# A change to a kernel

A Trainium2 kernel in Tile. Each change is traced through the code before it is run; then its result is given, and at the end why.

## The inputs

From the reference program:

~~~python
D_MODEL = 1024
BATCH = 1
SEQ = 256
DEPTH = 2
DEC_BATCH = 8
DEC_SEQ = 1
PAST_LEN = 1024
PAGE_SIZE = 128
N_A_LAYERS = DEPTH // 2
N_B_LAYERS = DEPTH - N_A_LAYERS
SSM_GROUP = 16
N_SSM_GROUPS = D_MODEL // SSM_GROUP
SSM_STATE = 64
DT_MIN = 1e-3
DT_MAX = 1e-1
DIL_WINDOWS = (128, 512, 2048)
DIL_RATES = (1, 4, 16)
N_DIL = 3
HEADS_PER_GROUP = 8
HEAD_DIM = 64
ATTN_WIDTH = HEADS_PER_GROUP * HEAD_DIM
D_FF = 2816
EPS = 1e-6
NEG = -1e30
kernel_name = 'yoco_s5_dilated_alibi_macaron'
~~~

The reference program's inputs, by name, type and shape:

~~~text
x_prompt: float32 [1, 256, 1024]
x_sample: float32 [8, 1, 1024]
state_ssm_re: float32 [1, 8, 64, 64]
state_ssm_im: float32 [1, 8, 64, 64]
cache_kv_w128: float32 [8, 128, 2, 8, 64]
cache_kv_w512: float32 [8, 512, 2, 8, 64]
cache_kv_w2048: float32 [8, 1024, 2, 8, 64]
norm_ffn1: float32 [2, 1024]
ffn1_w_in: float32 [2, 1024, 5632]
ffn1_w_out: float32 [2, 2816, 1024]
norm_mix: float32 [2, 1024]
norm_ffn2: float32 [2, 1024]
ffn2_w_in: float32 [2, 1024, 5632]
ffn2_w_out: float32 [2, 2816, 1024]
norm_kv: float32 [1024]
norm_final: float32 [1024]
ssm_log_dt: float32 [1, 64]
ssm_lambda_re: float32 [1, 64, 64]
ssm_lambda_im: float32 [1, 64, 64]
ssm_b_re: float32 [1, 64, 64, 16]
ssm_b_im: float32 [1, 64, 64, 16]
ssm_c_re: float32 [1, 64, 16, 64]
ssm_c_im: float32 [1, 64, 16, 64]
ssm_d: float32 [1, 64, 16]
glu_w: float32 [1, 1024, 2048]
glu_b: float32 [1, 2048]
attn_w_q: float32 [1, 1024, 1536]
attn_w_kv: float32 [1024, 3072]
attn_w_o: float32 [1, 512, 1024]
~~~

## The kernel

This version passes the check below. Parts that the changes do not touch are left out, as marked.

~~~python
import math
import numpy as np
import concourse.bass as bass
from concourse import mybir
F32 = mybir.dt.float32
F32R = mybir.dt.float32r
I32 = mybir.dt.int32
AF = mybir.ActivationFunctionType
ALU = mybir.AluOpType
AX = mybir.AxisListType
PSUM = bass.MemoryType.PSUM
P = 128
KC = 8
NPR = 256
NS = 8
N = NPR + NS
HC = 22
GP = 32
EPS = 1e-6
DIL = (1, 4, 16)
NCACHE = (128, 128, 64)
NKEY = (129, 129, 65)
THIRDS = ((0, 8), (8, 15), (15, 22))
KVQ = (('k', 0), ('q', 0), ('k', 1), ('q', 1), ('q', 2), ('k', 2), ('k', 3), ('q', 3), ('v', 0), ('v', 1), ('v', 2), ('v', 3))
PARTS = ((5.5, 'scores', 0, 1), (5.5, 'sample_q', 0), (6, 'scores', 0, 0), (6.5, 'probs', 0, 0), (7.5, 'norms', 0, 0),
# ... lines 26 to 45 left out
WO = 3
POOL_LOWS = (2, 3, 5, 6, 7, 8, 9, 12, 14, 17, 22, 23, 25, 28, 29, 30, 31, 33, 36, 37, 39, 40, 42)
PARAM_STEPS = 12
WARM0 = 12
NBLK = 4 * (2 * HC * KC + HC * KC) + 16 * KC + 12 * KC + 24 * KC + 8 * 4
def weight_plan():
    plan = []
    def ffn(which, layer):
        for a, b in THIRDS:
            for i in range(a, b):
                for c in (i, HC + i):
                    plan.append((which + "_w_in", layer, [(k, c) for k in range(KC)]))
            for o in range(KC):
                plan.append((which + "_w_out", layer, [(k, o) for k in range(a, b)]))
# ... lines 60 to 75 left out
class Program:
    def __init__(self, tc, I, O):
        self.tc, self.nc, self.I, self.O = tc, tc.nc, I, O
# ... lines 79 to 93 left out
    def name(self, s):
        self.uid += 1
        return f"{s}_{self.uid}"
    def T(self, pool, shape, tag, dt=F32, bufs=1):
        return pool.tile(list(shape), dt, tag=tag, name=self.name(tag), bufs=bufs)
    def bank(self, tag):
        return self.ps.tile([P, 512], F32, tag=tag, bufs=self.psb[tag], name=self.name(tag))
    def ts(self, out, a, s1, op0, s2=None, op1=None, eng=None):
        e = eng or self.nc.vector
        if op1 is None:
            e.tensor_scalar(out=out, in0=a, scalar1=s1, scalar2=None, op0=op0)
        else:
            e.tensor_scalar(out=out, in0=a, scalar1=s1, scalar2=s2, op0=op0, op1=op1)
    def stt(self, out, a, s, b, op0, op1):
        self.nc.vector.scalar_tensor_tensor(out=out, in0=a, scalar=s, in1=b, op0=op0, op1=op1)
    def tt(self, out, a, b, op, eng=None):
        (eng or self.nc.vector).tensor_tensor(out=out, in0=a, in1=b, op=op)
    def mul(self, out, a, b, eng=None):
        self.tt(out, a, b, ALU.mult, eng)
    def add(self, out, a, b, eng=None):
        self.tt(out, a, b, ALU.add, eng)
    def sub(self, out, a, b, eng=None):
        self.tt(out, a, b, ALU.subtract, eng)
    def load(self):
        n = len(self.raws)
        if n == len(self.plan):
            return
        m = len(self.plan[n][2])
        raw = self.T(self.wp, [P, 1024], "wraw", bufs=3)
        src = self.I["w"][self.woff * P * P:(self.woff + m) * P * P]
        self.nc.sync.dma_start(raw[:, :m * P], src.rearrange("(p f) -> p f", p=P))
        self.woff += m
        self.raws.append(raw)
# ... lines 127 to 141 left out
    def low(self, n=None):
        while self.todo and (n is None or n > 0):
            self.sub(*self.todo.pop(0), eng=self.nc.gpsimd if self.lows in self.pool_lows else None)
            self.load()
            self.lows += 1
            n = None if n is None else n - 1
    def slab(self, name, layer, blocks, ahead=0):
        n = self.used
        assert self.plan[n] == (name, layer, blocks), (self.plan[n], name, layer, blocks)
        self.used += 1
        self.low(n + 1 - self.lows - ahead)
        return self.conv[n]
    def mm3(self, out, blk, act, first, last):
        nc = self.nc
        wh, wl = blk
        ah, al = act
        nc.tensor.matmul(out, wh, ah, start=first, stop=False)
        nc.tensor.matmul(out, wh, al, start=False, stop=False)
        nc.tensor.matmul(out, wl, ah, start=False, stop=last)
    def block(self, name, layer, c, acts, k0=0, tag="mm"):
        w = self.slab(name, layer, [(k0 + k, c) for k in range(len(acts))])
        pt = self.bank(tag)
        for k, a in enumerate(acts):
            self.mm3(pt[:, :N], w[k], a, k == 0, k == len(acts) - 1)
        self.high()
        return pt
    def pair(self, specs, acts, tag="mm", between=None, at=0):
        n = len(acts)
        mm = self.nc.tensor.matmul
        ws = [self.slab(name, layer, [(k0 + k, c) for k in range(n)], i) for i, (name, layer, c, k0) in enumerate(specs)]
        pts = [self.bank(tag)[:, :N] for _ in specs]
        for pt, w in zip(pts, ws):
            for k in range(n - 1):
                mm(pt, w[k][0], acts[k][0], start=(k == 0), stop=False)
                mm(pt, w[k][0], acts[k][1], start=False, stop=False)
        for pt, w in zip(pts, ws):
            for k in range(n - 1):
                mm(pt, w[k][1], acts[k][0], start=False, stop=False)
                if between is not None and pt is pts[at // 8] and k == at % 8:
                    between()
            self.mm3(pt, w[n - 1], acts[n - 1], False, True)
            self.high()
        return pts
    def flush(self):
        for fn in self.due:
            fn()
        self.due = []
# ... lines 189 to 214 left out
    def rsqrt(self, r, v, n, mid=None):
        m = n // 2
        cut = (slice(0, m), slice(m, n))
        a = self.T(self.wk, [P, n], "t1", bufs=2)
        b = self.T(self.wk, [P, n], "t2", bufs=2)
        def both(fn):
            for c in cut:
                fn(r[:, c], v[:, c], a[:, c], b[:, c])
# ... lines 223 to 232 left out
    def stat(self):
        pt = self.bank("aux")
        n = len(self.ss)
        for i, x in enumerate(self.ss):
            w = self.ones if x.dtype == F32R else self.ones.bitcast(F32)
            self.nc.tensor.matmul(pt[:, :N], w, x, start=(i == 0), stop=(i == n - 1))
        return pt
    def total(self):
        ss, sq = self.ss
        self.stt(ss, ss, KC * EPS, sq, ALU.add, ALU.add)
        self.ss = [ss]
    def parts(self):
        ss, sq = self.ss
        hi = self.T(self.wk, [P, N], "t1", F32R, bufs=2)
        lo = self.T(self.wk, [P, N], "t2", F32R, bufs=2)
        self.stt(hi, ss, KC * EPS, sq, ALU.add, ALU.add)
        self.total()
        self.sub(lo, ss, hi.bitcast(F32))
        self.ss = [hi, lo]
    def norm(self, tag="r", pool=None, pt=None, mid=None):
        if pt is None:
            pt = self.stat()
        r = self.T(pool or self.wk, [P, N], tag)
        self.rsqrt(r, pt[:, :N], N, mid)
        return r
    def hg(self, c, which, tag="hg"):
        g = self.gains[:, which, c:c + 1]
        return self.split(self.act, f"{tag}{c}", self.h[c], g)
    def ffn(self, which, layer, hg, post, norm, filler=iter(()), hurry=False):
        nc = self.nc
        win, wout = which + "_w_in", which + "_w_out"
        r = None
        for third, (a, b) in enumerate(THIRDS):
            hid = []
            for i in range(a, b):
                t1 = self.T(self.wk, [P, N], "t1", bufs=2) if r is not None else None
                if i == 0:
                    pts = []
                    self.parts()
                    if not hurry:
                        self.low()
                    pa, pb = self.pair([(win, layer, i, 0), (win, layer, HC + i, 0)], hg,
                                       between=None if hurry else lambda: pts.append(self.stat()), at=10)
                    if hurry:
                        pre = [self.block(win, layer, 1, hg, tag="aux")]
                        pts.append(self.stat())
                        pre.append(self.block(win, layer, HC + 1, hg, tag="aux"))
                    r = norm(pt=pts[0], mid=lambda: self.low(1))
                    t1 = self.T(self.wk, [P, N], "t1", bufs=2)
                    self.mul(t1, pa[:, :N], r)
                    nc.scalar.activation(t1, t1, AF.Silu)
                    self.low()
                    next(filler, None)
                else:
                    tag = "aux" if i == 1 else "mm"
                    pa = pre[0] if hurry and i == 1 else self.block(win, layer, i, hg, tag=tag)
                    self.mul(t1, pa[:, :N], r)
                    nc.scalar.activation(t1, t1, AF.Silu)
                    self.low()
                    next(filler, None)
                    pb = pre[1] if hurry and i == 1 else self.block(win, layer, HC + i, hg, tag=tag)
                t2 = self.T(self.wk, [P, N], "t2", bufs=2)
                self.mul(t2, pb[:, :N], r)
                self.mul(t2, t2, t1)
                hid.append(self.split(self.act, f"hid{i - a}", t2, mid=self.low if i < b - 1 else None))
                self.low()
                next(filler, None)
            for o in range(KC):
                if o == 0:
                    pts = self.pair([(wout, layer, k, a) for k in range(2)], hid)
                elif o > 1:
                    pts = [None, self.block(wout, layer, o, hid, k0=a)]
                if o == 0:
                    pt = pts[0]
                else:
                    pt = pts[1]
                self.stt(self.h[o], pt[:, :N], 0.5, self.h[o], ALU.mult, ALU.add)
                if third == 2:
                    self.flush()
                    post(o)
                if o == KC - 1:
                    self.flush()
                if o < KC - 1 or third < 2 or not hurry:
                    self.low()
                next(filler, None)
    def build(self):
        tc, nc, I = self.tc, self.nc, self.I
        self.psb = {"mm": 4, "aux": 4}
        with (
            tc.tile_pool(name="const", bufs=1) as self.cp,
            tc.tile_pool(name="weights", bufs=1) as self.wp,
            tc.tile_pool(name="acts", bufs=1) as self.act,
            tc.tile_pool(name="work", bufs=1) as self.wk,
            tc.tile_pool(name="ps", bufs=1, space=PSUM) as self.ps,
            tc.manual_schedule(),
        ):
            nc.scalar.preload_act_table(AF.Silu)
            self.gains = self.cp.tile([P, 8, KC], F32, name="gains")
            self.hx = [self.act.tile([P, KC // 2, N], F32, name=f"h{k}") for k in range(2)]
            self.h = [self.hx[c // 4][:, c % 4] for c in range(KC)]
            def load_x(c):
                nc.sync.dma_start(self.hx[c // 4][:, c % 4:c % 4 + 2], I["x"][:, c:c + 2])
            self.ones = self.cp.tile([P, P], F32R, name="ones")
            t = self.T(self.wk, [P, P], "t1", bufs=2)
            nc.vector.memset(t, 1.0 / (P * KC))
            nc.vector.tensor_copy(self.ones, t)
            self.ident = self.cp.tile([P, P], F32, name="ident")
            with tc.tile_pool(name="s5", bufs=1) as self.s5:
                self.prm = self.s5.tile([P, 3, GP], F32, name="prm")
                load_x(0)
                nc.sync.dma_start(self.gains, I["gains"])
                load_x(2)
                self.load()
                load_x(4)
                load_x(6)
                self.load()
                nc.sync.dma_start(self.prm, I["ssm"])
                self.load()
                self.s5_load()
                nc.sync.dma_start(self.ident, I["ident"])
                fill = self.s5_build()
                next(fill)
                hg = []
                self.ss = []
                warm = self.bank("aux")
                for _ in range(WARM0):
                    nc.tensor.matmul(warm[:, :P], self.ones.bitcast(F32), self.ones.bitcast(F32), start=True, stop=True)
                sq = [self.T(self.act, [P, N], f"hid{c}l") for c in range(KC)]
                def square(c):
                    nc.scalar.activation(sq[c], self.h[c], AF.Square)
                def add(a, b):
                    self.add(sq[a], sq[a], sq[b])
                for c in range(KC):
                    hg.append(self.hg(c, 0))
                    self.flush()
                    if c == 3:
                        square(0)
                        self.high()
                square(1)
                self.high()
                self.low(2)
                square(2)
                square(3)
                self.high()
                add(0, 1)
                add(2, 3)
                self.low()
                for c in range(4, 8):
                    square(c)
                add(0, 2)
                add(4, 5)
                add(4, 6)
                add(0, 4)
                self.ss = [sq[0], sq[7]]
                def post(o):
                    self.square(o)
                    if o in (2, 3):
                        self.s5_up(o - 2)
                self.ffn("ffn1", 0, hg, post, self.norm, fill, True)
                for _ in fill:
                    pass
                hg = self.s5_mixer()
            nxt, kvt = [], []
            with tc.tile_pool(name="kvp", bufs=1) as self.kv:
                def post(o):
                    self.square(o)
                    nxt.append(self.hg(o, 3))
                def fill():
                    for _ in range(4):
                        yield
                    for o in range(KC):
                        yield
                        kvt.append(self.split(self.kv, f"hkv{o}", self.h[o], self.gains[:, 4, o:o + 1]))
                        yield
                        self.flush()
                    while True:
                        yield
                        self.fetch(1)
                def norm(**k):
                    self.rkv = self.norm("rkv", self.kv, **k)
                    return self.rkv
                self.ffn("ffn2", 0, hg, post, self.norm)
                hg, nxt2 = nxt, []
                def post(o):
                    self.square(o)
                    nxt2.append(self.hg(o, 5))
                self.attn_load()
                self.ffn("ffn1", 1, hg, post, norm, fill())
                hg = self.attention(nxt2, kvt)
            def post(o):
                self.square(o)
                if o == 0:
                    self.ts(self.ss[0], self.ss[0], KC * EPS, ALU.add, eng=nc.gpsimd)
                nc.scalar.activation(self.h[o], self.h[o], AF.Copy, scale=self.gains[:, 7, o:o + 1])
            self.ffn("ffn2", 1, hg, post, self.norm)
            pt = self.stat()
            self.forms()
            r = self.norm(pt=pt)
            for c in range(KC):
                self.mul(self.h[c], self.h[c], r, nc.gpsimd if c in (2, 5) else None)
                if c % 2:
                    (nc.scalar if c % 4 > 1 else nc.sync).dma_start(self.O["y"][:, c - 1:c + 1],
                                                                    self.hx[c // 4][:, c % 4 - 1:c % 4 + 1])
    def forms(self):
        mm = self.nc.tensor.matmul
        ws = [w for slab in self.conv[-2:] for w, _ in slab][:8]
        x = self.slabs[-3]
        b = self.T(self.wk, [P, 264 + P], "t2", mybir.dt.bfloat16, bufs=2)
        self.nc.gpsimd.memset(b, 1.0)
        def group(n, m, w, a):
            z = self.bank("mm")
            for i in range(n):
                mm(z[:, :m], w(i), a, start=True, stop=True)
        any_ = lambda i: ws[i % len(ws)]
        group(8, 264, any_, x[:, 0:264])
        group(8, 256, any_, x[:, 0:256])
        group(8, 128, any_, x[:, 0:128])
        group(6, 512, any_, x[:, 0:512])
        group(8, 264, lambda i: ws[0], x[:, 0:264])
        group(8, 264, any_, x[:, 6:270])
        group(8, 264, lambda i: b[:, 264:], b[:, :264])
        group(8, 264, lambda i: any_(i)[0:64], x[0:64, 0:264])
        group(8, 64, any_, x[:, 0:64])
    def s5_load(self):
        nc, I, s5 = self.nc, self.I, self.s5
        self.G = [s5.tile([P, GP, 4, 32], F32, name=f"G{j}") for j in range(2)]
        self.Tm = s5.tile([P, GP, 4, 32], F32, name="Tm")
        self.glub = s5.tile([P, 16], F32, name="glub")
        nc.sync.dma_start(self.glub, I["glub"])
        self.s0 = s5.tile([P, 2, GP, NS], F32, name="s0")
        nc.sync.dma_start(self.s0, I["s0"])
        self.fins = s5.tile([P, 2, GP, NS], F32, name="fins")
        self.inj = [s5.tile([P, GP, P], F32, name=f"inj{j}") for j in range(2)]
        self.rot = [s5.tile([P, GP, 64], F32, name=f"rot{j}") for j in range(2)]
        self.fin = s5.tile([P, 2, GP], F32, name="fin")
        self.ap = [s5.tile([P, GP, 5], F32, name=f"ap{j}") for j in range(2)]
        self.mag4 = s5.tile([P, GP], F32, name="mag4")
        self.ur = [None] * KC
    def fma(self, out, a, s, b, op0, op1, eng):
        self.ts(out, a, s, op0, eng=eng)
        self.tt(out, out, b, op1, eng)
    def exp(self, out, x, tmp, e):
        a, b, c = tmp[:3]
        self.ts(a, x, -87.0, ALU.max, 88.0, ALU.min, e)
        self.ts(b, a, 1.4426950408889634, ALU.mult, 12582912.0, ALU.add, e)
        self.ts(b, b, -12582912.0, ALU.add, eng=e)
        self.fma(c, b, -0.693359375, a, ALU.mult, ALU.add, e)
        self.fma(a, b, 2.12194440e-4, c, ALU.mult, ALU.add, e)
        self.ts(c, a, 1.0 / 5040, ALU.mult, eng=e)
        for k in (1.0 / 720, 1.0 / 120, 1.0 / 24, 1.0 / 6, 0.5, 1.0):
            self.fma(c, c, k, a, ALU.add, ALU.mult, e)
        self.ts(c, c, 1.0, ALU.add, eng=e)
        self.ts(a.bitcast(I32), b, 127.0, ALU.add, 8388608.0, ALU.mult, e)
        self.mul(out, c, a, e)
    def wrap(self, y, x, shift, add, tmp, e):
        C1, C2, C3 = 6.28125, 1.93500518798828125e-3, 3.01991598195675e-7
        k, z = tmp
        self.ts(k, x, 1.0 / (2 * math.pi), ALU.mult, shift, ALU.add, e)
        self.ts(k, k, 12582912.0, ALU.add, eng=e)
        self.ts(k, k, -12582912.0, ALU.add, eng=e)
        self.fma(y, k, -C1, x, ALU.mult, ALU.add, e)
        self.fma(z, k, -C2, y, ALU.mult, ALU.add, e)
        self.fma(y, k, -C3, z, ALU.mult, ALU.add, e)
        if add:
            self.ts(y, y, add, ALU.add, eng=e)
        self.ts(y, y, -3.1415925, ALU.max, 3.1415925, ALU.min, e)
    def cmul(self, o, a, b, t, eng=None):
        self.mul(t[0], a[0], b[0], eng)
        self.mul(t[1], a[1], b[1], eng)
        self.sub(o[0], t[0], t[1], eng)
        self.mul(t[0], a[0], b[1], eng)
        self.mul(t[1], a[1], b[0], eng)
        self.add(o[1], t[0], t[1], eng)
    def s5_build(self):
        nc, I, s5 = self.nc, self.I, self.s5
        pg = nc.gpsimd
        sm = lambda n: s5.tile([P, GP], F32, name=self.name(n))
        li, lr, ldt = self.prm[:, 1], self.prm[:, 0], self.prm[:, 2]
        scr = self.T(s5, [P, 16, GP], "A")
        t = [scr[:, k] for k in range(3)]
        t2 = [scr[:, k] for k in range(10, 12)]
        ys = [scr[:, k] for k in range(12, 14)]
        dt, x, am, den = (scr[:, k] for k in range(3, 7))
        cc = [scr[:, 7 + k] for k in range(2)]
        mag = sm("mag")
        u = [sm("u") for _ in range(2)]
        nc.vector.memset(self.G[0], 0.0)
        pg.memset(self.G[1], 0.0)
        self.exp(dt, ldt, t, pg)
        self.mul(x, li, dt, pg)
        self.mul(den, lr, lr, pg)
        self.mul(t[0], li, li, pg)
        self.add(den, den, t[0], pg)
        self.wrap(ys[1], x, 0.0, 0.0, t2, pg)
        self.wrap(ys[0], x, 0.25, math.pi / 2, t2, pg)
        self.mul(x, lr, dt, pg)
        self.exp(mag, x, t, pg)
        yield
        nc.vector.reciprocal(den, den)
        for j in range(2):
            nc.scalar.activation(u[j], ys[j], AF.Sin)
        ap = self.ap
        for j in range(2):
            pg.memset(ap[j][:, :, 0], 1.0 - j)
            self.mul(ap[j][:, :, 1], mag, u[j], pg)
        self.ts(am, ap[0][:, :, 1], -1.0, ALU.add, eng=pg)
        for o, (y0, y1, op) in enumerate(((am, ap[1][:, :, 1], ALU.add), (ap[1][:, :, 1], am, ALU.subtract))):
            self.mul(t[0], y0, lr, pg)
            self.mul(t[1], y1, li, pg)
            self.tt(t[0], t[0], t[1], op, pg)
            self.mul(cc[o], t[0], den, pg)
        for k in (2, 3, 4):
            self.cmul([ap[j][:, :, k] for j in range(2)], [ap[j][:, :, k - 1] for j in range(2)],
                      [ap[j][:, :, 1] for j in range(2)], t, pg)
        qn = self.T(s5, [P, 2, 4, GP], "D0")
        tq = [self.T(s5, [P, 3, GP], f"P{j}") for j in range(2)]
        qr = self.T(s5, [P, 2, 4, GP], "dec")
        self.ccs = s5.tile([P, 2, GP], F32, name="ccs")
        self.cmul([qn[:, j, 1:4] for j in range(2)], [cc[j][:, None].to_broadcast([P, 3, GP]) for j in range(2)],
                  [ap[j][:, :, 1:4].rearrange("p g k -> p k g") for j in range(2)], tq, pg)
        for j in range(2):
            pg.tensor_copy(qn[:, j, 0], cc[j])
            pg.tensor_copy(self.ccs[:, j], cc[j])
        nap = s5.tile([P, GP, 5], F32, name="nap")
        self.ts(nap, ap[1], -1.0, ALU.mult, eng=pg)
        src = {}
        def fetch(c, *names):
            for n in names if c < KC else ():
                src[n] = self.T(s5, {"br": [P, 2, 4, 4, 16], "bc": [P, 4, 4, 16]}[n], n)
                nc.sync.dma_start(src[n], I[n][c])
        self.ts(self.glub, self.glub, 0.5, ALU.mult, eng=pg)
        fetch(0, "br", "bc")
        for _ in range(PARAM_STEPS):
            yield
        for q in range(4):
            for k in range(4):
                nc.scalar.copy(qr[32 * (3 - k):32 * (3 - k) + 32, :, q], qn[32 * q:32 * q + 32, :, k])
            yield
        e = [u, [sm("e") for _ in range(2)]]
        tp = [sm("tp") for _ in range(2)]
        for k in range(2):
            self.cmul(e[1], e[0], e[0], tp, pg)
            e = e[::-1]
        rot = self.rot
        for j in range(2):
            pg.memset(rot[j][:, :, 0], 1.0 - j)
        self.mul(t[0], mag, mag, pg)
        self.mul(self.mag4, t[0], t[0], pg)
        pg.memset(self.Tm, 0.0)
        def rotation():
            e_, m = e, 1
            while m < 64:
                n = min(GP, 256 // m)
                for g in range(0, GP, n):
                    gs = slice(g, g + n)
                    big = [self.T(s5, [P, 256], f"P{j}", bufs=1) for j in range(2)]
                    eb = [e_[0][j][:, gs, None].to_broadcast([P, n, m]) for j in range(2)]
                    self.cmul([rot[j][:, gs, m:2 * m] for j in range(2)], [rot[j][:, gs, 0:m] for j in range(2)], eb,
                              [b[:, :n * m].rearrange("p (a b) -> p a b", b=m) for b in big], pg)
                    if m > 2:
                        yield
                if m < 32:
                    self.cmul(e_[1], e_[0], e_[0], tp, pg)
                    e_ = e_[::-1]
                m *= 2
            big = [self.T(s5, [P, GP, NS], f"P{j}", bufs=1) for j in range(2)]
            ab = [ap[j][:, :, 1, None].to_broadcast([P, GP, NS]) for j in range(2)]
            self.cmul([self.fins[:, j] for j in range(2)], [self.s0[:, j] for j in range(2)], ab, big, pg)
            yield
        rots = rotation()
        bbz2 = [[self.T(s5, [P, 4, 32], f"B{i}{j}", bufs=1) for j in range(2)] for i in range(2)]
        g02 = [[self.T(s5, [P, 4, 32], f"C{i}{j}", bufs=1) for j in range(2)] for i in range(2)]
        ni = self.T(s5, [P, 4, 4, 32], "A", bufs=1)
        dd = s5.tile([P, KC, 32], F32, name="dd")
        nc.sync.dma_start(dd, I["dd"])
        for z in (*bbz2[0], *bbz2[1], *g02[0], *g02[1], ni):
            pg.memset(z, 0.0)
        hv = ((slice(0, 64), slice(0, 16)), (slice(64, 128), slice(16, 32)))
        def matrices(c):
            bbz, g0 = bbz2[c % 2], g02[c % 2]
            gs = slice(4 * c, 4 * c + 4)
            br, bc = src["br"], src["bc"]
            tn = [self.T(s5, [P, 4, 4, 16], f"D{k}", bufs=1) for k in range(2)]
            qb = [qr[:, j, :, gs, None].to_broadcast([P, 4, 4, 16]) for j in range(2)]
            for o, op in enumerate((ALU.subtract, ALU.add)):
                self.mul(tn[0], br[:, o], qb[0])
                self.mul(tn[1], br[:, 1 - o], qb[1])
                nv = ni.rearrange("p g b t -> p b g t")
                for k in range(2):
                    bs = slice(2 * k, 2 * k + 2)
                    self.tt(nv[:, bs, :, 16 * k:16 * k + 16], tn[0][:, bs], tn[1][:, bs], op)
                nc.vector.transpose(self.inj[o][:, gs].rearrange("p g q -> p (g q)"),
                                    ni.rearrange("p g b t -> p (g b t)"))
                yield
            fetch(c + 1, "br")
            tg = [self.T(s5, [P, 4, 4, 16], f"P{k}", bufs=1) for k in range(2)]
            cr, ci = (bc[:, k, :, None, :].to_broadcast([P, 4, 4, 16]) for k in (2, 3))
            pr, pi, npi = (z[:, gs, 1:5, None].to_broadcast([P, 4, 4, 16]) for z in (ap[0], ap[1], nap))
            for o, (y0, y1) in enumerate(((pr, pi), (npi, pr))):
                self.mul(tg[0], cr, y0, pg)
                self.mul(tg[1], ci, y1, pg)
                for ps_, cs in hv:
                    self.sub(self.G[o][ps_, gs, :, cs], tg[0][ps_], tg[1][ps_], pg)
            for ps_, cs in hv:
                nc.scalar.copy(g0[0][ps_, :, cs], bc[ps_, 2])
                nc.scalar.mul(g0[1][ps_, :, cs], bc[ps_, 3], -1.0)
            yield
            tb = [z.rearrange("p a b c -> p (a b c)")[:, :64].rearrange("p (a b) -> p a b", b=16) for z in tg]
            cb = [self.ccs[:, j, gs, None].to_broadcast([P, 4, 16]) for j in range(2)]
            for o, op in enumerate((ALU.subtract, ALU.add)):
                self.mul(tb[0], bc[:, o], cb[0], pg)
                self.mul(tb[1], bc[:, 1 - o], cb[1], pg)
                for ps_, cs in hv:
                    self.tt(bbz[o][ps_, :, cs], tb[0][ps_], tb[1][ps_], op, pg)
            fetch(c + 1, "bc")
            yield
        def lags(c):
            bbz, g0 = bbz2[c % 2], g02[c % 2]
            gs = slice(4 * c, 4 * c + 4)
            kp = self.bank("aux")
            for part in range(2):
                for o in range(2):
                    for j in range(4):
                        if part == 0:
# ... lines 657 to 670 left out
        def spread(c):
            m = matrices(c) if c < KC else iter(())
            g = lags(c - 1) if c else iter(())
            for n in range(5):
                next(m, None)
                next(g, None)
                if n == 4:
                    next(rots, None)
                yield
        for c in range(KC + 1):
            yield from spread(c)
        for _ in rots:
# ... lines 683 to 686 left out
    def s5_up(self, c):
        nc = self.nc
        h, g = self.h[c], self.gains[:, 1, c:c + 1]
        up = self.upk[c % 4]
        e = (lambda out, x: nc.scalar.activation(out, x, AF.Copy, scale=g)) if c > 3 else (
            lambda out, x: self.ts(out, x, g, ALU.mult))
        e(up[:, :, 8:72], h[:, :NPR].rearrange("p (m s) -> p s m", s=4))
        e(up[:, 0, 0:8], h[:, NPR:])
        e(up[:, 3, 72:80], h[:, NPR:])
    def s5_sel(self, c, tag):
        nc, up = self.nc, self.upk[c % 4]
        pt = self.selb[c] = self.bank(tag)
        for j in range(4):
            for s in range(4):
                nc.tensor.matmul(pt[32 * s:32 * s + 32, j * 80:j * 80 + 80], self.ident[:, 32 * j:32 * j + 32],
                                 up[:, s], start=True, stop=True, tile_position=(0, 32 * s))
    def s5_scale(self, c, rr):
        u = self.ur[c] = self.T(self.act, [P, 4, 80], f"hg{c}h")
        self.mul(u, self.selb.pop(c)[:, :320].rearrange("p (a b) -> p a b", b=80),
                 rr[:, None, :].to_broadcast([P, 4, 80]))
    def s5_mixer(self):
# ... lines 708 to 711 left out
        for c in range(2):
            self.s5_sel(c, "mm")
        pt = self.bank("aux")
        for s in range(4):
            for c0, cols in ((8, lambda z: z[:, :NPR].rearrange("p (m s) -> p s m", s=4)[:, s]),
                             (0, lambda z: z[:, NPR:]), (72, lambda z: z[:, NPR:])):
                n = 64 if c0 == 8 else 8
                out = pt[32 * s:32 * s + 32, c0:c0 + n]
                nc.tensor.matmul(out, self.ones.bitcast(F32)[:, 0:32], cols(self.ss[0]), start=True, stop=True,
                                 tile_position=(0, 32 * s))
        for c in range(2, 6):
            self.s5_up(c)
        for c in (2, 3, 4, 5):
            self.s5_sel(c, "mm" if c < 4 else "aux")
        self.s5_up(6)
        self.s5_up(7)
        rr = s5.tile([P, 80], F32, name="rr")
        self.rsqrt(rr, pt[:, :80], 80)
        NB = 2
# ... lines 731 to 736 left out
        def stage_v(c):
            u = self.ur[c]
            st[c] = v = [self.bank("mm" if c in (1, 3) else "aux") for _ in range(2)]
            for o in range(2):
                for j in range(4):
                    nc.tensor.matmul(v[o][:, j * 72:j * 72 + 72], self.inj[o][:, 4 * c + j], u[:, j, 8:80],
                                     start=True, stop=True)
        def stage_m(c):
            v = [z[:, :288].rearrange("p (a b) -> p a b", b=72) for z in st.pop(c)]
            gs = slice(4 * c, 4 * c + 4)
            C, S = rot[0][:, gs], rot[1][:, gs]
            tmp = [self.T(wk, [P, 4, 64], tag, bufs=1 + (tag[0] == "t")) for tag in ("t1", "t2", "t1", ("r", "ss")[c % 2])]
# ... lines 749 to 759 left out
        def stage_x(c):
            tmp = st.pop(c)
            z = self.T(s5, [P, 2, 4, 64], "A")
            for o in range(2):
                nc.vector.tensor_tensor_scan(
                    out=z[:, o].rearrange("p a b -> p (a b)"), data0=dec.rearrange("p a b -> p (a b)"),
                    data1=tmp[2 * o].rearrange("p a b -> p (a b)"), initial=0.0, op0=ALU.mult, op1=ALU.add)
            gs = slice(4 * c, 4 * c + 4)
            C, S = rot[0][:, gs], rot[1][:, gs]
            if c < 2:
# ... lines 770 to 786 left out
        def stage_y(c):
            x, u = st.pop(c), self.ur[c]
            yp = self.bank("aux")
            for s in range(4):
                c0 = 0 if s == 0 else 8
# ... lines 792 to 805 left out
        def stage_g(c, i):
            if i == 0:
                if c == 0:
                    glu.extend(self.bank("mm") for _ in range(2 * NB))
                if c % 2 == 0:
                    self.gw = self.slab("glu_w", 0, cols(c))
            w = self.gw[4 * (c % 2):4 * (c % 2) + 4]
            self.mm3(glu[i][:, :N], w[i], acc[c], c == 0, c == KC - 1)
            if i == 2 * NB - 1 and c % 2:
                self.high()
        def gate(o, pv, pz):
            t1 = self.T(wk, [P, N], "t1", bufs=2)
            t2 = self.T(wk, [P, N], "t2", bufs=2)
            nc.scalar.activation(t2, pz[:, :N], AF.Tanh, bias=self.glub[:, 8 + o:9 + o], scale=0.5)
            nc.scalar.activation(t1, pv[:, :N], AF.Identity, bias=self.glub[:, o:o + 1], scale=0.5)
            return t1, t2
        def out(o, t1, t2):
            self.stt(t1, t2, 1.0, t1, ALU.add, ALU.mult)
            self.add(self.h[o], self.h[o], t1)
            self.square(o)
            hg.append(self.hg(o, 2))
            if o < KC - 1:
                self.low()
            self.flush()
# ... lines 830 to 835 left out
        for t in range(KC + 2):
# ... lines 837 to 849 left out
            if t == 0:
                self.s5_sel(6, "mm")
                self.s5_sel(7, "mm")
                stage_v(2)
            if t >= 3:
# ... lines 855 to 872 left out
        w = self.slab("glu_w", 0, [(k, 2) for k in range(KC)])
        p2 = [self.bank("aux")]
        for k in range(KC - 1):
            self.mm3(p2[0][:, :N], w[k], acc[k], k == 0, False)
        for i in range(2 * NB):
            self.mm3(glu[i][:, :N], w7[4 + i], acc[7], False, True)
        t0 = gate(0, glu[0], glu[1])
        self.high()
        self.mm3(p2[0][:, :N], w[7], acc[7], False, True)
        t1 = gate(1, glu[2], glu[3])
        self.high()
# ... lines 884 to 892 left out
    def attn_load(self):
        nc, I, kv = self.nc, self.I, self.kv
        self.bias = kv.tile([P, 1152], F32, name="bias")
        nc.sync.dma_start(self.bias, I["bias"])
        self.sbias = kv.tile([P, 323], F32, name="sbias")
        nc.sync.dma_start(self.sbias, I["sbias"])
        self.dmask = kv.tile([P, 8, 64], F32, name="dmask")
        nc.sync.dma_start(self.dmask, I["dmask"])
        self.sel = kv.tile([P, 4], F32, name="sel")
        nc.sync.dma_start(self.sel, I["sel"])
        self.SS = [kv.tile([P, 323], F32, name=f"SS{q}") for q in range(2)]
        self.vs = kv.tile([P, 4, 3, NS], F32, name="vs")
        self.pn = kv.tile([P, 4, 3, NS], F32, name="pn")
        self.pr = kv.tile([P, 2, 3, 4], F32, name="pr")
# ... lines 907 to 915 left out
    def fetch(self, n):
        for _ in range(min(n, len(self.loads))):
            self.loads.pop(0)()
    def load_k(self, j):
        def load(q, g):
            t = self.T(self.kv, [P, 4, NKEY[g]], f"kc{g}", bufs=2)
            self.nc.sync.dma_start(t, self.I[f"kc{g}"][j, q])
            self.kc[j, q, g] = t
        for q in range(2):
            for g in range(3):
                self.loads.append(lambda q=q, g=g: load(q, g))
    def load_v(self, q, i):
        def load(b):
            if b == 0:
                if i < 2 or q == 0:
                    v = self.T(self.kv, [P, 4, 512], "vc", bufs=4)
                    if i == 2:
                        self.v2 = v
                self.vc[q, i] = self.v2[64 * q:64 * q + 64] if i == 2 else v
            self.nc.sync.dma_start(self.vc[q, i][:, b:b + 2], self.I[f"vc{i}"][:, 4 * q + b:4 * q + b + 2])
        for b in (0, 2):
            self.loads.append(lambda b=b: load(b))
# ... lines 938 to 960 left out
    def tokens(self, j, g, t):
        nc = self.nc
        x = t["v", g]
        vt = self.T(self.kv, [P, 2, P], f"vt{g}", bufs=2)
        z = self.bank("aux")
        for k in range(2):
            nc.tensor.transpose(z[:, k * P:(k + 1) * P], x[:, k * P:(k + 1) * P], self.ident)
        nc.scalar.copy(vt, z[:, :256].rearrange("p (a b) -> p a b", b=P))
        t["vt", g] = vt
    def sample_q(self, j, t):
        nc, kv = self.nc, self.kv
        qb = t["qb"] = self.T(kv, [P, 3, NS, 32], "qb")
        nc.gpsimd.memset(qb, 0.0)
        for g in range(3):
            for k in range(2):
                ps_ = slice(64 * k, 64 * k + 64)
                nc.gpsimd.tensor_copy(qb[ps_, g, :, 2 * j + k], t["q", g][ps_, NPR:])
            for q in range(2):
                nc.gpsimd.tensor_copy(self.kc[j, q, g][:, :, 128 if g == 0 else 0],
                                      t["k", g][:, NPR + 4 * q:NPR + 4 * q + 4])
    def sample_scores(self, j, q, t):
        nc = self.nc
        pt = self.bank("aux")
        for g, c0 in enumerate((0, 194, 129)):
            kc = self.kc.pop((j, q, g))
            for b in range(4):
                nc.tensor.matmul(pt[32 * b:32 * b + 32, c0:c0 + NKEY[g]], t["qb"][:, g, 4 * q + b], kc[:, b],
                                 start=True, stop=True, tile_position=(0, 32 * b))
        self.add(self.SS[q], self.sbias if j == 0 else self.SS[q], pt[:, :323])
    def exps(self, *ss):
        nc, kv = self.nc, self.kv
        ms = [self.T(kv, [P, 1], "m", bufs=4) for _ in ss]
        ls = [self.T(kv, [P, 1], "l", bufs=4) for _ in ss]
        for s, m, l in zip(ss, ms, ls):
            nc.vector.tensor_reduce(out=m, in_=s, axis=AX.X, op=ALU.max, negate=True)
            nc.scalar.activation(s, s, AF.Exp, bias=m, accum_out=l)
        return ls
    def scale(self, ss, ls):
        for s, l in zip(ss, ls):
            self.nc.vector.reciprocal(l, l)
            self.nc.scalar.activation(s, s, AF.Copy, scale=l)
    def scores(self, j, k, t):
        nc, kv = self.nc, self.kv
        ps_ = slice(64 * k, 64 * k + 64)
        sl = 2.0 ** (-(2 * j + k) / 3.0)
        b0, b1, b2 = (self.bank("aux") for _ in range(3))
        dst = ((b0, 0), (b0, 256), (b1, 0))
        for g in range(3):
            kt, qt = t["k", g], t["q", g]
            z, o = dst[g]
            nc.tensor.matmul(z[:, o:o + 256], qt[ps_, 128:256], kt[ps_, 0:256], start=True, stop=True)
            nc.tensor.matmul(b2[:, g * P:(g + 1) * P], qt[ps_, 0:128], kt[ps_, 0:128], start=True, stop=True)
        s1 = self.T(kv, [P, 768], "S1", bufs=2)
        s0 = self.T(kv, [P, 384], "S0", bufs=2)
# ... lines 1015 to 1018 left out
    def probs(self, j, k, t):
        t["l", k] = self.exps(*t["p", k])
    def norms(self, j, k, t):
        self.scale(t["p", k], t["l", k])
    def turn(self, j, k, g, t):
# ... lines 1024 to 1029 left out
        else:
            if g == 0:
                t["pt", k] = self.T(self.kv, [P, 3, 384], "PT", bufs=4)
            pt = t["pt", k][:, g, 0:256], t["pt", k][:, g, 256:384]
        z = self.bank("aux")
        nc.tensor.transpose(z[:, 0:128], s0[:, g * P:(g + 1) * P], self.ident)
        for kk in range(2):
# ... lines 1037 to 1039 left out
        if j == 2:
            for x, c in zip(pt, (slice(0, 256), slice(256, 384))):
                copy(x, z[:, c])
        else:
            copy(t["pt", k][:, g], z[:, :384])
        t["pt", k, g] = pt
    def values(self, j, t):
        nc = self.nc
        z = self.bank("aux")
        for g in range(3):
            for kk in range(2):
# ... lines 1051 to 1058 left out
    TILES = ((0, 128), (195, 128), (130, 64))
    NEW = (128, 194, 129)
    def sample_probs(self):
        self.sl = self.exps(*self.SS)
    def sample_norms(self):
        self.scale(self.SS, self.sl)
    def sample_turn(self, q):
        nc = self.nc
        z = self.bank("aux")
        ps_ = slice(64 * q, 64 * q + 64)
        for i, (c0, n) in enumerate(self.TILES):
            if i == 2:
                c0, n = c0 - 64 * q, n + 64 * q
            nc.tensor.transpose(z[:n, i * P:(i + 1) * P], self.SS[q][:, c0:c0 + n], self.ident)
        pT = self.T(self.kv, [P, 384], "spT", bufs=2)
        nc.scalar.copy(pT[:, 0:256], z[:, 0:256])
        nc.scalar.copy(pT[ps_, 256:384], z[ps_, 256:384])
        self.spT[q] = pT
    def sample_new(self):
        nc = self.nc
        for q in range(2):
            for g, c in enumerate(self.NEW):
                self.ts(self.pr[:, q, g], self.sel, self.SS[q][:, c:c + 1], ALU.mult)
        z = self.bank("aux")
        zv = z[:, :96].rearrange("p (j q x) -> p j q x", j=4, q=2)
        for j in range(4):
            nc.tensor.matmul(z[:, 24 * j:24 * j + 24], self.dmask[:, 2 * j:2 * j + 2].rearrange("p a b -> p (a b)"),
                             self.pr.rearrange("p q g b -> p (q g b)"), start=True, stop=True)
        for q in range(2):
            nc.scalar.copy(self.pn[:, :, :, 4 * q:4 * q + 4], zv[:, :, q].rearrange("p j (g b) -> p j g b", g=3))
    def sample_values(self, q):
        nc, kv = self.nc, self.kv
        o = self.bank("aux")
        for i, (c0, n) in enumerate(self.TILES):
            r0 = 64 * q if i == 2 else 0
            for b in range(4):
                nc.tensor.matmul(o[32 * b:32 * b + 32, :],
                                 self.spT[q][r0:r0 + n, i * P + 32 * b:i * P + 32 * b + 32], self.vc[q, i][:, b],
                                 start=(i == 0), stop=(i == 2), tile_position=(r0, 32 * b))
        om = self.om[q] = self.T(kv, [P, 4, NKEY[0]], "kc0", bufs=2).rearrange(
            "p a b -> p (a b)")[:, :512].rearrange("p (a b) -> p a b", b=64)
        self.mul(om, o.rearrange("p (a b) -> p a b", b=64), self.dmask)
    def sample_out(self, *js):
        nc, kv = self.nc, self.kv
        if js[0] == 0:
            z = self.bank("aux")
            zv = z[:, :32].rearrange("p (j b) -> p j b", b=NS)
            for q in range(2):
                for j in range(4):
                    nc.tensor.matmul(zv[:, j, 4 * q:4 * q + 4],
                                     self.om[q][:, 2 * j:2 * j + 2].rearrange("p a b -> p (a b)"),
                                     self.sel, start=True, stop=True)
            self.mo = self.T(kv, [P, 4, NS], "mo")
            nc.scalar.copy(self.mo, zv)
        a = slice(js[0], js[-1] + 1)
        self.mul(self.pn[:, a], self.pn[:, a], self.vs[:, a])
        for g in range(3):
# ... lines 1116 to 1120 left out
    def attention(self, hq, hkv):
# ... lines 1122 to 1128 left out
        def due(n):
            while parts and parts[0][0] <= n:
                part, *a = parts.pop(0)[1:]
                if part in ("scores", "probs", "norms", "turn", "tokens", "values", "sample_q", "sample_scores"):
                    a.append(t[a[0]])
                getattr(self, part)(*a)
# ... lines 1135 to 1145 left out
        for o in range(WO):
            if o % 2 == 0:
                w = self.slab("attn_w_o", 0, [(k, o + i) for i in range(2) for k in range(4)])
                ws += [w[0:4], w[4:8]]
            pts.append(self.bank("mm" if o < 4 else "aux"))
            for k in range(3):
                self.mm3(pts[o][:, :N], ws[o][k], self.mg[k], k == 0, False)
            due(37 + o)
        for o in range(KC):
            if o < WO:
                pt = pts[o]
                self.mm3(pt[:, :N], ws[o][3], self.mg[3], False, True)
            else:
                if o % 2 == 0:
                    w = self.slab("attn_w_o", 0, [(k, o + i) for i in range(2) for k in range(4)])
                pt = self.bank("mm")
                for k in range(4):
                    self.mm3(pt[:, :N], w[4 * (o % 2) + k], self.mg[k], k == 0, k == 3)
# ... lines 1164 to 1197 left out
def _pair(a):
    a = a.reshape((GP, 2, 64) + a.shape[2:])
    a = np.moveaxis(a, 0, 2)
    return a.reshape((P, GP) + a.shape[3:])
def _arrays(v):
    A = dict(_tables())
# ... lines 1204 to 1216 left out
    A["br"] = np.tile(br, (1, 4, 1, 1, 1, 1))
# ... lines 1218 to 1231 left out
_OUT = {"y": (P, KC, N), "kv": (24, P, N), "sp": (P, 2, GP), "ss": (P, 2, GP, NS)}
def kernel(**inputs):
# ... lines 1234 to 1237 left out
    arrays = _arrays(v)
    nc = bacc.Bacc("TRN2", target_bir_lowering=False, num_devices=1)
    I = {k: nc.dram_tensor(f"in_{k}", a.shape, mybir.dt.from_np(a.dtype), kind="ExternalInput").ap()
         for k, a in arrays.items()}
    I["w"] = nc.dram_tensor("in_w", (NBLK * P * P,), F32, kind="ExternalInput").ap()
    O = {k: nc.dram_tensor(f"out_{k}", s, F32, kind="ExternalOutput").ap() for k, s in _OUT.items()}
# ... lines 1244 to 1260 left out
    def unpair(a):
        a = a.reshape((2, 64, GP) + a.shape[2:])
        return np.moveaxis(a, 2, 0).reshape((64, 64) + a.shape[3:])
# ... lines 1264 to 1271 left out
~~~

## The check

Each version is built for the chip and then run in the instruction-level simulator with its race detector on. The run must end, and the outputs must be finite and agree with the reference within bounds. A version can fail by a data race, a semaphore race, a deadlock, NaN or inf, wrong values, a read of memory that it has not written, or a refusal by the build. The simulator fills memory that was never written with NaN and refuses most reads of bytes that still belong to an earlier tile. Tile gives a tile its slot at its first write; tiles of one tag take their slots in the order in which the code first writes them, while other ready work may be reordered; a deadlock over slots is found when the kernel is built. The race detector takes semaphore waits and drains, with what follows from them, as order. Queue order serves between TensorE's matmuls and transposes, except in the row-tile case below; on another engine it does not order a compute instruction's write after an earlier compute instruction's read, whatever the distance. It also counts as data races, when nothing orders them, two engines on one PSUM bank and 32-partition quadrant, reads included; two matmuls from different row tiles of one tiling mode into one bank and quadrant; and two Pool instructions in which different Q7 cores both read or both write the same 16 partitions, the cores being counted from each operand's start partition. A wait on an engine's compute instruction covers its earlier compute instructions. Most reads of SBUF or PSUM bytes last written under another tensor's name are refused, padding included.

## Change 1, to the kernel above

~~~diff
--- before.py
+++ after.py
@@ -453,6 +453,11 @@
         group(8, 264, lambda i: b[:, 264:], b[:, :264])
         group(8, 264, lambda i: any_(i)[0:64], x[0:64, 0:264])
         group(8, 64, any_, x[:, 0:64])
+        for same in (True, False):
+            z = [self.bank("mm") for _ in range(2)]
+            for i in range(16):
+                ps_ = slice(64 * (i % 2), 64 * (i % 2) + 64)
+                mm(z[0 if same else i % 2][:, :264], any_(i // 2)[ps_], x[ps_, 0:264], start=True, stop=True)
     def s5_load(self):
         nc, I, s5 = self.nc, self.I, self.s5
         self.G = [s5.tile([P, GP, 4, 32], F32, name=f"G{j}") for j in range(2)]
~~~

### Trace

1. The diff has one hunk, appended to `forms`. It adds two trips of `same`. Each trip takes two tiles of tag "mm" (`psb` gives 4 slots, each tile `[P, 512]` F32, one 2 KiB bank) and issues 16 matmuls with `start=True, stop=True`. Operands are `any_(i // 2)[ps_]` and `x[ps_, 0:264]`, with `ps_` alternating between 0:64 and 64:128. The output is `z[...][:, :264]`. No SBUF tile, DMA or explicit semaphore is added.

2. The loop by hand for `same = True`, where the index `0 if same else i % 2` is always 0:
- i=0: `ps_` 0:64, weight `ws[0][0:64]`, output `z[0][:, :264]`.
- i=1: `ps_` 64:128, weight `ws[0][64:128]`, output `z[0][:, :264]`.
- i=8: `ps_` 0:64, `any_(4)`, output `z[0]`.
- i=15: `ps_` 64:128, `any_(7)`, output `z[0]`.
All 16 write partitions 0 to 127 and columns 0 to 263, that is bytes 0 to 1055 of one bank in all four quadrants. `z[1]` is never written in this trip.

3. Are the operands legal for TensorE? The stationary operand is 64 partitions by 128 columns, and the moving operand is 64 partitions by 264 columns; both are in SBUF and start at the same partition, 0 or 64. The output has 264 fp32 columns, under the 512 of a bank. The Trainium skill, "TensorE: Matmul & The Clock Gate", says that the row of the tile position follows the start partition of `lhsT` and `rhs`, one of 0, 32, 64 or 96. No `tile_position` is passed. How the builder derives it is not printed, but with operands at 0 and 64 the only positions that fit the rule are rows 0 and 64. Even i and odd i are therefore two row tiles of one 64-row, 128-column mode.

4. Are the bytes that are read written first? `ws` comes from `self.conv[-2:]` and `x` from `self.slabs[-3]`; their writers lie in `high` and the lines left out. The printed reads bound the range: `group(6, 512, any_, x[:, 0:512])` reads all 128 partitions of columns 0 to 511, and `any_` reads whole weight blocks for i up to 7. The new reads are partition halves of those same bytes under the same names, with `i // 2` at most 7. No byte outside the earlier reads is touched.

5. What orders i=0 against i=1? Both are TensorE writes to the same bytes of `z[0]`, neighbours in the queue, with no instruction of another engine between them and no wait written in the code. The check accepts queue order between TensorE instructions except across row tiles, and it counts two matmuls from different row tiles of one tiling mode into one bank and quadrant as a data race. The Trainium skill, "PSUM — Partial Sum Buffer", says that different row tiles cannot use one bank at the same time, that software must synchronise them, and that such a pair was measured to raise the collision error from 4 fp32 columns per matmul upward; here there are 264. Within one tile, Tile gives two TensorE instructions queue order only and leaves this case to the author. The TensorE page's finding that matmuls start and end in program order does not separate them, since row tiles overlap in time. No printed line closes the suspicion. The pair recurs at every step from i=0 to i=15.

6. Does the existing 64-row group show the same pattern? `group(8, 264, lambda i: any_(i)[0:64], x[0:64, 0:264])` stays on row 0 for all eight matmuls, so it has one row tile per bank. The alternation of row tiles into one bank within `forms` is new.

7. The trip `same = False`: even i write `z[0]` from row 0, odd i write `z[1]` from row 64. Two live tiles have separate banks, so within the trip each bank sees one row tile. Its banks are reused "mm" slots, and any conflict with an earlier tile's writer would come after step 5 in program order.

8. Slots: the nine `group` tiles and the new ones have only TensorE writers and no readers, so each can be released once its matmuls end. At most two written tiles are live against 4 slots. `pt` from `stat` is an "aux" tile, read afterwards by `self.norm(pt=pt)`, and is in another bank. No cycle over slots appears. The unwritten `z[1]` of the first trip gets no slot, as slots are given at first write; whether the builder objects to an unused tile, the Trainium skill does not say.

9. Values: no instruction reads any new `z`, so `y` and the other outputs do not depend on these matmuls. They are extra timing forms beside an unchanged computation.

10. Weighing: the cross-row-tile writes into `z[0]` at i=0 and i=1 are present on every schedule and match a case that the check names. A refusal by the build is possible but rests on nothing printed. The forecast is a data race on the PSUM bank of `z[0]` in the first trip.

Verdict before the run: it fails with a data race (chance of passing: 9 in 100).

### Result

The version failed with a data race.

~~~text
PsumBankConflict: PSUM bank conflict (core 0): PE WRITE(mm_2338_14497) and the earlier PE WRITE(mm_2338_14497) both use PSUM bank 7, partitions 0-31, and nothing orders them: the earlier instruction is PE instruction #8829 and engine PE is only synchronized with PE instructions through #8796. PSUM collision: two Tensor Engine matmuls from different row tiles (stationary operands at SBUF partitions 0 and 64, tiling mode 64x128) write the same PSUM bank quadrant (partitions 0-127 and 0-127) without ordering. The PE array runs different row tiles of one tiling mode concurrently; on trn2 this is NRT error 1004 (PSUM_COLLISION) at 4 or more fp32 columns per matmul and silently wrong sums at 1-2 columns.
Prior Instruction I-14499 :  PE Matmult wait:S[PE_49]>=8796 out=[dt.float32@mm_2338_14497_set:[[512, 128], [1, 264]]] in=[dt.float32r@whi_2310_14262_set:[[1024, 64], [1, 264]], dt.float32r@whi_2314_14293_set:[[1024, 64], [1, 128]]] start_tensor_calc=True stop_tensor_calc=True tile_size=(64, 128) tile_position=(0, 0) 
Current Instruction I-14500 :  PE Matmult out=[dt.float32@mm_2338_14497_set:[[512, 128], [1, 264]]] in=[dt.float32r@whi_2310_14262_set+65536:[[1024, 64], [1, 264]], dt.float32r@whi_2314_14293_set+65536:[[1024, 64], [1, 128]]] start_tensor_calc=True stop_tensor_calc=True tile_size=(64, 128) tile_position=(64, 0) 
~~~

## Trying a fix

Step 5 found it: #8829 (I-14499, row 0) and I-14500 (row 64) write `z[0]` in bank 7, while PE is synchronised only through #8796. A semaphore wait between neighbours is needed; a VectorE read between them supplies it and keeps the alternating writes into one bank.

~~~diff
--- before.py
+++ after.py
@@ -454,4 +454,5 @@
         group(8, 264, lambda i: any_(i)[0:64], x[0:64, 0:264])
         group(8, 64, any_, x[:, 0:64])
+        seen = self.T(self.wk, [P, 16], "t1", bufs=2)
         for same in (True, False):
             z = [self.bank("mm") for _ in range(2)]
@@ -459,4 +460,6 @@
                 ps_ = slice(64 * (i % 2), 64 * (i % 2) + 64)
                 mm(z[0 if same else i % 2][:, :264], any_(i // 2)[ps_], x[ps_, 0:264], start=True, stop=True)
+                if same:
+                    self.nc.vector.tensor_copy(seen[:, i:i + 1], z[0][:, 0:1])
     def s5_load(self):
         nc, I, s5 = self.nc, self.I, self.s5
~~~

Each copy waits for its matmul, and the next matmul overwrites the column read, so it waits for the copy; all 15 neighbouring pairs become ordered. `seen` takes 64 bytes of an existing "t1" slot. The second trip may reuse the bank of the earlier 64-row group, but its waits, following the first trip, come after that group. The remaining risk is the slot's history in left-out lines, which seems small. Chance of passing: 88 in 100.

The patched version passed the check.

The run confirms that a VectorE read between neighbours closes the race on `z[0]`; the patched version was not run on a chip. The patch cures the fault and keeps both trips. It gives up any overlap of the row tiles in the `same` trip, whose form now includes 16 copies and the waits between them. No other printed place in `forms` shows the slip. Neither of the patch's two edits was tested alone.

## Why change 1 failed

The deciding rule comes from the Trainium skill, "PSUM — Partial Sum Buffer": different row tiles must not use one bank at once, and software has to separate them. Before the change, each tile in `forms` was written from a single row position, so queue order was enough. A chip would meet the fault too: that page measured status 1004 from 4 fp32 columns per matmul, and 264 exceeds 4, even though nothing read `z` (not run on a chip).

The trace in hindsight. Step 5 decided it, using steps 2 and 3. Step 3 inferred rows 0 and 64 from an unprinted derivation, which the message confirms. Step 4 rested on writers that are left out, bounded by earlier reads; the patched version makes the same reads and passed. The result settles step 8's doubt, since the build accepted the unwritten `z[1]`. Step 7's open point about reused "mm" slots raised no report in the patched version, where the second trip runs behind the ordered first one. Step 5's recurrence through i=15 was not shown by itself, as one pair was reported.

To carry over. When added matmuls slice their operands at different start partitions, list for each PSUM tile which row tiles of one tiling mode write it. Two of them in one bank and quadrant need separate tiles, or a wait or an explicit drain between them, even where nothing reads the output.
